# A change to a kernel

A Trainium2 kernel in raw Bass. Each change is traced through the code before it is run; then its result is given, and at the end why.

## The inputs

From the reference program:

~~~python
D_MODEL = 1024
BATCH = 1
SEQ = 512
DEPTH = 2
DEC_BATCH = 1
DEC_SEQ = 32
PAST_LEN = 128
CHUNK = 64
N_MIXERS = 2
N_POOL_LAYERS = (DEPTH + 1) // 2
N_ATTN_LAYERS = DEPTH // 2
POOL_WINDOWS = (2, 4, 8, 16)
N_POOL_GROUPS = 4
POOL_GROUP = D_MODEL // N_POOL_GROUPS
POOL_HIST = max(POOL_WINDOWS) - 1
N_HEADS = 16
HEAD_DIM = D_MODEL // N_HEADS
LEFT_CHUNKS = 8
BAND_CHUNKS = LEFT_CHUNKS + 1
REL_MAX = 256
N_REL = CHUNK + REL_MAX
N_GROUPS = 4
EXPERTS_PER_GROUP = 8
N_EXPERTS = N_GROUPS * EXPERTS_PER_GROUP
TOP_K = 2
D_EXPERT = D_MODEL // 2
MOE_BLOCK = 128
EPS = 1e-6
kernel_name = "streaming_pool_bandattn_hmoe"
f32 = jnp.float32
_drawn_inputs = setup_inputs
def setup_inputs(seed: int = 0) -> dict:
    key = jax.random.key(seed)
    ks = jax.random.split(key, 24)
    def nrm(k, shape, scale):
        return scale * jax.random.normal(k, shape, f32)
    kv_keep = min(LEFT_CHUNKS * CHUNK, PAST_LEN)
    return {
        "x_prompt": nrm(ks[0], (BATCH, SEQ, D_MODEL), 1.0),
        "x_sample": nrm(ks[1], (DEC_BATCH, DEC_SEQ, D_MODEL), 1.0),
        "cache_pool": nrm(ks[2], (N_POOL_LAYERS, DEC_BATCH, POOL_HIST, D_MODEL), 1.0),
        "cache_k": nrm(ks[3], (N_ATTN_LAYERS, DEC_BATCH, kv_keep, N_HEADS, HEAD_DIM), 1.0),
        "cache_v": nrm(ks[4], (N_ATTN_LAYERS, DEC_BATCH, kv_keep, N_HEADS, HEAD_DIM), 1.0),
        "norm_mix": 1.0 + nrm(ks[5], (DEPTH, D_MODEL), 0.02),
        "norm_ffn": 1.0 + nrm(ks[6], (DEPTH, D_MODEL), 0.02),
        "pool_w": nrm(ks[7], (N_POOL_LAYERS, N_POOL_GROUPS, POOL_GROUP, POOL_GROUP), POOL_GROUP ** -0.5),
        "pool_scale": 0.3 + nrm(ks[8], (N_POOL_LAYERS, D_MODEL), 0.05),
        "attn_w_qkv": nrm(ks[9], (N_ATTN_LAYERS, D_MODEL, 3 * D_MODEL), D_MODEL ** -0.5),
        "attn_w_o": nrm(ks[10], (N_ATTN_LAYERS, D_MODEL, D_MODEL), D_MODEL ** -0.5),
        "attn_q_gain": 1.0 + nrm(ks[11], (N_ATTN_LAYERS, HEAD_DIM), 0.02),
        "attn_k_gain": 1.0 + nrm(ks[12], (N_ATTN_LAYERS, HEAD_DIM), 0.02),
        "attn_rel_bias": nrm(ks[13], (N_ATTN_LAYERS, N_HEADS, N_REL), 0.1),
        "moe_w_r1": nrm(ks[14], (DEPTH, D_MODEL, N_GROUPS), D_MODEL ** -0.5),
        "moe_b_r1": nrm(ks[15], (DEPTH, N_GROUPS), 0.01),
        "moe_w_r2": nrm(ks[16], (DEPTH, N_GROUPS, D_MODEL, EXPERTS_PER_GROUP), D_MODEL ** -0.5),
        "moe_b_r2": nrm(ks[17], (DEPTH, N_GROUPS, EXPERTS_PER_GROUP), 0.01),
        "moe_w_gate": nrm(ks[18], (DEPTH, N_EXPERTS, D_MODEL, D_EXPERT), D_MODEL ** -0.5),
        "moe_w_up": nrm(ks[19], (DEPTH, N_EXPERTS, D_MODEL, D_EXPERT), D_MODEL ** -0.5),
        "moe_w_down": nrm(ks[20], (DEPTH, N_EXPERTS, D_EXPERT, D_MODEL), D_EXPERT ** -0.5),
    }
def setup_inputs(seed=0):
    import zlib
    import numpy as np
    out = dict(_drawn_inputs(seed))
    spreads = {}
    factors = {'attn_q_gain': 6.623, 'attn_k_gain': 3.13, 'moe_b_r1': 3.589, 'attn_rel_bias': 2.718}
    for name, (base, spread) in spreads.items():
        noise = np.random.default_rng([zlib.crc32(name.encode()), seed]).standard_normal(out[name].shape)
        drawn = base * np.exp(spread * noise) if base else spread * noise
        out[name] = __import__('jax').numpy.asarray(drawn.astype(out[name].dtype))
    for name, factor in factors.items():
        out[name] = (out[name] * factor).astype(out[name].dtype)
    return out
~~~

## The kernel

This version passes the check below. Parts that the changes do not touch are left out, as marked.

~~~python
from contextlib import ExitStack
import numpy as np
import concourse.bass as bass
from concourse import mybir
P = 128
F32 = mybir.dt.float32
F32R = mybir.dt.float32r
I32 = mybir.dt.int32
ALU = mybir.AluOpType
ACT = mybir.ActivationFunctionType
AX = mybir.AxisListType
EPS = 1e-6
POOL_WINDOWS = (2, 4, 8, 16)
HIST = max(POOL_WINDOWS) - 1
HALO = 16
BLK = 64
NEG = -1e30
PAD = 4096.0
# ... lines 19 to 24 stand in the diff
        a = np.asarray(a, np.float32)
        if a.ndim == 1:
            a = np.broadcast_to(a, (P, a.size))
        a = a.reshape(P, -1)
        at = sum(x.shape[1] for x in parts)
        cols[name] = (at, a.shape[1])
        parts.append(a)
    p = np.arange(P)
    put("before", p[:, None] < p[None, :])
    put("ones", np.ones((P, P)))
# ... lines 35 to 40 stand in the diff
        inside = (d >= 0) & (d < w)
        bands += [inside / np.float32(w) - np.eye(P),
                  inside / np.minimum(p + 1, w)[None, :].astype(np.float32) - np.eye(P)]
        put(f"band_halo{g}", ((d + P < w)[:, :HALO]) / np.float32(w))
        with_history = np.zeros((P, SS), np.float32)
# ... lines 46 to 48 left out
    tok = np.arange(NT)[None, :] * P + p[:, None]
# ... lines 50 to 63 left out
def encoder(nc, A, O, cols):
    S, D = A["x_prompt"].shape[1:]
    SS = A["x_sample"].shape[1]
    T = S + SS
    NT = -(-T // P)
    ROWS = [P] * (NT - 1) + [SS]
    assert S == (NT - 1) * P and SS == 32 and T == S + SS
    KT = D // P
    NH, HD = A["cache_k"].shape[3:]
    PAIRS = NH // 2
    KEEP = A["cache_k"].shape[2]
    L, NEXP, _, FE = A["moe_w_gate"].shape
    FT = FE // P
    NG = A["moe_w_r1"].shape[2]
    EPG = A["moe_w_r2"].shape[3]
    NR = NG + NEXP
# ... lines 80 to 82 left out
    PW = D // len(POOL_WINDOWS)
    XROWS = T
    SLOTS = 3
    QUARTERS = 4
    SLOT = KT * 512
    QUART = SLOT // QUARTERS
# ... lines 89 to 92 left out
    with ctx:
        def sb(name, shape, dt=F32):
            return ctx.enter_context(nc.sbuf_tensor(name, shape, dt))
        def sem(name):
            return ctx.enter_context(nc.semaphore(name))
        def per_layer(name):
            return [sem(f"{name}_{l}") for l in range(L)]
# ... lines 100 to 119 left out
        gain = sb("gain", [P, D])
# ... lines 121 to 126 left out
        rstd = sb("rstd", [P, 4, NT])
# ... lines 128 to 133 left out
        gcol_first = [sb(f"gcol_first{u}", [BLK, 1], I32) for u in range(2)]
        gcol = sb("gcol", [P, 1], I32)
        ps = ctx.enter_context(nc.psum_tensor("ps", [P, 8, 512], F32))
        def const(name, rows=P):
            at, n = cols[name]
            return cst[0:rows, at:at + n]
# ... lines 140 to 143 left out
        xg = nat[:, 0:D]
# ... lines 145 to 148 left out
        qk_flat = qk[:, :, :].rearrange("p a n -> p (a n)")
        qT = qk[:, 0, :].rearrange("p (c t) -> p c t", c=PAIRS)
        kT = qk[:, 1, :].rearrange("p (c t) -> p c t", c=PAIRS)
        rows_h = qk_flat[:, 0:NT * D].rearrange("p (i d) -> p i d", i=NT)
        at = NT * D
# ... lines 154 to 158 left out
        silu = nat[0:BLK, 4 * D:4 * D + FE]
# ... lines 160 to 164 left out
        att_gain = qk_flat[:, 2 * KT * T - 2 * D:2 * KT * T - D]
        pool_gain = qk_flat[:, 0:D]
# ... lines 167 to 173 stand in the diff
        FIRST = 2
        taken = {"nat": 2 * D, "qk": route_at}
        def scratch(where, *shape):
            n = int(np.prod(shape))
            flat = nat[:, :] if where == "nat" else qk_flat
# ... lines 179 to 209 left out
        r["S"] = nc.alloc_sbuf_tensor_at("slot_rows", [P, PT, BLK], F32R, offset=nat_at + 4 * D)[:, :, :]
        r["Vi"] = nc.alloc_sbuf_tensor_at("index_rows", [P, 2, NT, NB], F32R, offset=gain_at)[:, :, :, :]
# ... lines 212 to 222 stand in the diff
        IOTA = D - T
        iota = [ffn_gain[:, T:D], gain[:, T:T + T - IOTA]]
        assert P < IOTA < T and T + T - IOTA <= D
        hT_route = third_pair[:, 0, :].rearrange("p (k t) -> p k t", k=KT)
        oT = hT_route
# ... lines 228 to 232 left out
        rw_groups = xT_flat[:, 0:KT * NG]
        rw_experts = xT_flat[:, KT * NG:KT * NR].rearrange("p (g n) -> p g n", g=NG)
        early_rows = third_pair[:, 1, :]
        def route_row(i):
            a = early_rows[:, i * D:(i + 1) * D] if i < NT - 1 else xT_flat
            return a[0:ROWS[i], :]
# ... lines 239 to 245 left out
        BIASES = 3
# ... lines 247 to 260 left out
        consts_in = sem("consts_in")
# ... lines 262 to 268 stand in the diff
        gate_in = [sem(f"gate_in{s}") for s in range(BUFFERS)]
# ... lines 270 to 275 left out
        dve_own = sem("dve_own")
        std_ready = sem("std_ready")
        h_ready = sem("h_ready")
# ... lines 279 to 281 left out
        x_mixed = per_layer("x_mixed")
        rows_out = sem("rows_out")
        hT_ps = sem("hT_ps")
        hT_hi_sb = sem("hT_hi_sb")
        hT_sb = sem("hT_sb")
# ... lines 287 to 292 stand in the diff
        chosen = sem("chosen")
# ... lines 294 to 303 left out
        gcol_set = per_layer("gcol_set")
# ... lines 305 to 317 stand in the diff
        gu_ps = sem("gu_ps")
        y_ps = sem("y_ps")
        y_lo = per_layer("y_lo")
        y_hi = per_layer("y_hi")
# ... lines 322 to 379 left out
        def tok(i):
            return slice(i * P, i * P + ROWS[i])
# ... lines 382 to 392 left out
        XT_BANK, HT_BANK, GU_BANK, Y_BANK = 0, 1, 2, 3
        S_BANK, PT_BANK, OT_BANK, WO_BANK = 0, 4, 6, 7
# ... lines 395 to 401 stand in the diff
        PROMPT_UNITS = PAIRS * TILES
# ... lines 403 to 413 left out
        def turn(ph, i):
            return TILES - 1 - i if ph == 3 and i < TILES else i
# ... lines 416 to 432 left out
        def wait_product(eng, piece, i):
            if i < NT - 2:
                eng.wait_ge(raw_ps, piece * (NT - 2) + i + 1)
            elif i == NT - 2:
                eng.wait_ge(quarters_used, QUARTERS * (piece + 1))
# ... lines 438 to 444 stand in the diff
            return NT * (EXPERT_PAIRS - 2) + i + 1
        block = ctx.enter_context(nc.Block())
        @block.sync
        def _(sp):
            def load_x(i):
                sp.dma_start(x[0:ROWS[i], i, :], x_source(i)).then_inc(x_in[i], 16)
            load_x(0)
            sp.dma_start(cst[:, :], A["consts"]).then_inc(consts_in, 16)
# ... lines 453 to 461 stand in the diff
            def weights(w, e):
# ... lines 463 to 469 left out
            for l in range(L):
# ... lines 471 to 478 left out
                if l == 0:
                    load_gate(l, 1, 1)
                    load_up(l, 1, 1)
                    sp.wait_ge(x_mixed[0], NT)
# ... lines 483 to 486 left out
                else:
                    sp.wait_ge(att_y, 2 * NT)
                    load_gate(l, 1, 1)
                    load_up(l, 1, 1)
# ... lines 491 to 497 stand in the diff
                    sp.wait_ge(part_gu_ps, (QUARTERS - 1) * l + q + 1)
                    for to, w in ((gate_slots[0], wg), (up_slots[0], wu)):
                        sp.dma_start(to[:, part], weights(w, 3 + l * NEXP)[:, part]).then_inc(parts_in, 16)
                part = slice((QUARTERS - 1) * QUART, SLOT)
                sp.wait_ge(gu_ps, l * NEXP + 1)
                sp.dma_start(gate_slots[0][:, part], weights(wg, 3 + l * NEXP)[:, part]).then_inc(gate_in[0], 16)
                sp.dma_start(up_slots[0][:, part], weights(wu, 3 + l * NEXP)[:, part]).then_inc(up_in[0], 16)
# ... lines 505 to 544 left out
                if l == 0:
# ... lines 546 to 558 left out
                    for i in range(NT):
# ... lines 560 to 562 left out
                        sp.dma_start(dst, v_nat[0:ROWS[i], i, half]).then_inc(v_second_out, 16)
# ... lines 564 to 573 left out
        def _(pool):
            def load_router(l):
                pool.dma_start(rw_groups, A["moe_w_r1"][l].rearrange("(p k) g -> p (k g)", k=KT)).then_inc(router_in[l], 16)
# ... lines 577 to 582 stand in the diff
                return pool.indirect_dma_start(
                    out=out, out_offset=None, in_=xn_dram[l],
                    in_offset=bass.IndirectOffsetOnAxis(ap=cols, axis=0),
                    bounds_check=XROWS - 1, oob_is_err=False)
            def gather_pair(l, m):
# ... lines 588 to 592 left out
                rows_in(l, xg, gcol[:, :]).then_inc(gathered[l], 16)
            def experts(l):
                pool.wait_ge(x_mixed[l], NT)
# ... lines 596 to 598 left out
                pool.memset(xg, 0.0).then_inc(zeroed, 1)
# ... lines 600 to 606 stand in the diff
                gather_pair(l, 1)
# ... lines 608 to 610 left out
                with pool.If(n_ovf > 0):
                    pool.wait_ge(gathered[l], 16 * EXPERT_PAIRS)
                    pool.wait_ge(xT_ps[l], EXPERT_PAIRS + 1)
                    with pool.Fori(0, n_ovf) as j:
# ... lines 615 to 618 left out
                        rows_in(l, xg[0:BLK, :], gcol_first[0][:, :]).then_inc(o_gathered[l], 16)
# ... lines 620 to 633 stand in the diff
            pack_router(0)
# ... lines 635 to 639 left out
            for m in range(units):
                j, i = divmod(m, NT)
                n = ROWS[i]
                if m == 0:
                    pool.wait_ge(qk_gain_in, 32)
                    pool.tensor_scalar(qk_gain[:, 0, :], qk_gain[:, 0, :], float(HD) ** -0.5, None,
                                       ALU.mult).then_inc(gain_scaled, 1)
# ... lines 647 to 694 left out
        def _(act):
            own = [0]
            def link(ins):
                own[0] += 1
                ins.then_inc(act_own, 1)
                act.wait_ge(act_own, own[0])
            def root_mean_square(ph, i, out):
                n = ROWS[i]
                link(act.activation(out, x[0:n, i, :], ACT.Square, accum_out=ssq[0:n, ph, i:i + 1]))
                act.activation(std[0:n, ph, i:i + 1], ssq[0:n, ph, i:i + 1], ACT.Sqrt,
                               bias=const("eps", n), scale=1.0 / D).then_inc(std_ready, 1)
# ... lines 706 to 735 left out
            def delta_out(i):
# ... lines 737 to 741 left out
                act.activation(dT[i % 2][:, :, 0:n],
                               ps[:, b:b + 2, :].rearrange("p b (c t) -> p (b c) t", c=4)[:, :, 0:n],
                               ACT.Copy).then_inc(delta_sb, 1)
            def row_squares(l, i):
                act.wait_ge(x_mixed[l], turn(1 + 2 * l, i) + 1)
                root_mean_square(1 + 2 * l, i, route_row(i))
            def store_row(l, i):
                ph = 1 + 2 * l
                act.wait_ge(h_ready, ph * NT + turn(ph, i) + 1)
                act.dma_start(xn_dram[l][i * P:i * P + ROWS[i], :], route_row(i)).then_inc(xn_stored[l], 16)
            def first_chunks(l, i):
# ... lines 753 to 761 stand in the diff
                act.wait_ge(route_exp_in, l * 2 + 2)
# ... lines 763 to 766 left out
            act.dma_start(ffn_gain[:, :], A["norm_ffn"][0:1, :].broadcast_to((P, D))).then_inc(ffn_gain_in, 16)
# ... lines 768 to 771 left out
            for i in range(1, NT):
                row_squares(0, i - 1)
                if i + 1 < NT:
                    delta_out(i + 1)
                if i == 1:
# ... lines 777 to 790 stand in the diff
            def xT_pair(l, half):
                act.wait_ge(xT_ps[l], half + 3)
                act.activation(xT[:, 1, :], ps[:, Y_BANK, :], ACT.Copy).then_inc(xT_sb[l], 1)
                act.activation(xT[:, 0, :], ps[:, XT_BANK, :], ACT.Copy).then_inc(xT_sb[l], 1)
# ... lines 795 to 800 left out
            def y_out(l, j, v, pairs, stage, bank=Y_BANK):
# ... lines 802 to 804 left out
                act.activation(y_high[v], ps[:, bank, :], ACT.Copy).then_inc(y_hi[l], 1)
            def experts(l):
                xT_first(l, 0)
                def body(b, par, half, stage):
# ... lines 809 to 811 left out
                        hidT_out(l, b - 1)
# ... lines 813 to 819 stand in the diff
                        xT_pair(l, half)
# ... lines 821 to 823 left out
                with act.If(n_ovf > 0):
                    with act.Fori(0, n_ovf) as j:
                        act.wait_ge(o_pe[l], j * 4 + 1)
                        act.activation(xT[:, 0, :], ps[:, XT_BANK, :], ACT.Copy).then_inc(o_act[l], 1)
                        act.wait_ge(o_pe[l], j * 4 + 2)
                        act.activation(silu, ps[BLK:P, GU_BANK, :], ACT.Silu).then_inc(o_act[l], 1)
# ... lines 830 to 832 left out
                        act.activation(y_high[2], ps[:, Y_BANK, :], ACT.Copy).then_inc(o_act[l], 1)
# ... lines 834 to 840 stand in the diff
            route_exps(0)
            experts(0)
            for k in range(2):
                src = A["attn_q_gain" if k == 0 else "attn_k_gain"]
                act.dma_start(qk_gain[:, k, :], src[0:1, :].broadcast_to((P, HD))).then_inc(qk_gain_in, 16)
# ... lines 846 to 877 left out
            def head_roots(m):
# ... lines 879 to 881 left out
                act.activation(qstat[0:n, c + 8:c + 16], qstat[0:n, c:c + 8], ACT.Sqrt,
                               bias=const("eps", n), scale=1.0 / HD).then_inc(q_std, 1)
# ... lines 884 to 905 left out
            EARLY_HEADS = 2
            for j in range(QKV_PIECES):
# ... lines 908 to 926 left out
                if j < QKV_PIECES - 2:
                    done = EARLY_HEADS if j == 0 else 0
# ... lines 929 to 977 left out
            for t in range(UNITS + 4):
# ... lines 979 to 987 left out
                if t == UNITS:
                    load_sqrt_table()
                    act.wait_ge(act_own, own[0])
                    act.activation(std[:, 3, 1:TILES], ssq[:, 3, 1:TILES], ACT.Sqrt, bias=const("eps"),
                                   scale=1.0 / D).then_inc(std_ready, TILES - 1)
# ... lines 993 to 1008 stand in the diff
                act.wait_ge(z_sb[1], finished(i))
                dst = O[0][0, i * P:(i + 1) * P, :] if i < NT - 1 else O[1][0]
                act.dma_start(dst, x[0:ROWS[i], i, :]).then_inc(rows_out, 16)
        @block.vector
        def _(dve):
            own = [0]
            def link(ins):
                own[0] += 1
                ins.then_inc(dve_own, 1)
                dve.wait_ge(dve_own, own[0])
# ... lines 1019 to 1023 left out
            def normalise(ph, i, out, g):
                n = ROWS[i]
                dve.wait_ge(std_ready, ph * NT + turn(ph, i) + 1)
                link(V.reciprocal(rstd[0:n, ph, i:i + 1], std[0:n, ph, i:i + 1]))
                scaled_rows(ph, i, out, g)
# ... lines 1029 to 1033 left out
            def transpose_out(ph, i):
                n = ROWS[i]
                b = transposed_bank(ph, i)
                if i == NT - 1:
                    dve.wait_ge(hT_ps, (ph - 1) * NT + i + 1)
                    V.tensor_copy(hT_sample[:, KT // 2:KT, 0:SS],
                                  ps[:, b + 1, :].rearrange("p (c t) -> p c t", c=4)[:, :, 0:n]).then_inc(hT_sb, 1)
                    return
                dve.wait_ge(hT_hi_sb, (ph - 1) * NT + i + 1)
                V.tensor_tensor(hT_lo[:, :, tok(i)], ps[:, b:b + 2, :].rearrange("p b (c t) -> p (b c) t", c=4)[:, :, 0:n],
# ... lines 1044 to 1053 stand in the diff
                normalise(1 + 2 * l, i, route_row(i), ffn_gain)
            def last_chunks(l, i):
# ... lines 1056 to 1080 stand in the diff
                ph = 1 + 2 * l
                lg = r["logit"]
                if l == 0:
                    dve.wait_ge(rows_out, 32)
# ... lines 1085 to 1102 stand in the diff
                sx = (P, NT, NEXP)
                link(V.reduce_max(r["m1"], l1, AX.X))
                ins = V.tensor_tensor(r["d1"], l1, bc(r["m1"], sg, 2), ALU.subtract)
                ins.then_inc(route_exp_in, 1)
# ... lines 1107 to 1129 left out
                for k in range(2):
                    a4 = r[f"a{k}"].unsqueeze(2).broadcast_to((P, NT, NG, EPG))
                    ins = V.tensor_tensor(r["A"][:, k, :, :].rearrange("p i (g e) -> p i g e", g=NG), a4, oh4, ALU.mult)
# ... lines 1133 to 1135 left out
                V.tensor_tensor(r["first"].rearrange("p (k i) b -> p k i b", k=2), r["A"][:, :, :, 0:FIRST],
                                bc(token, (P, 2, NT, FIRST), 3), ALU.mult)
# ... lines 1138 to 1145 left out
                link(V.tensor_tensor(tmp[:, 0, :, :].rearrange("p (k i) e -> p k i e", k=2), r["A"],
                                     bc(ranks, (P, 2, NT, NEXP), 1), ALU.mult))
                link(V.reduce_sum(pos, tmp[:, 0, :, :], AX.X))
                V.tensor_tensor(r["S"], bc(pos, so, 2), bc(const("iota_slot"), so, 1),
                                ALU.is_equal).then_inc(slots_ready, 1)
# ... lines 1151 to 1179 left out
                V.tensor_tensor(r["S"], bc(r["slot"], so, 2), bc(const("iota_slot"), so, 1), ALU.is_equal)
# ... lines 1181 to 1213 left out
            def count_tokens():
                link(V.tensor_tensor_scan(out=iota[0][:, 0:P], data0=f32(counting[:, 1, :]), data1=f32(counting[:, 1, :]),
                                          initial=-1.0, op0=ALU.mult, op1=ALU.add))
                for first in range(P, T, P):
                    for part, at in ((iota[0], 0), (iota[1], IOTA)):
                        lo, hi = max(first, at), min(first + P, at + part.shape[1])
                        if lo < hi:
                            ins = V.tensor_scalar(part[:, lo - at:hi - at], iota[0][:, lo - first:hi - first],
# ... lines 1222 to 1243 left out
            def experts(l):
                def body(b, par, half, stage):
# ... lines 1246 to 1251 left out
                        count_tokens()
# ... lines 1253 to 1259 stand in the diff
                        dve.wait_ge(hidT_ps[l], b)
                    gated(b, silu, hidden).then_inc(hidden_sb[l], 1)
# ... lines 1262 to 1267 left out
                with dve.If(n_ovf > 0):
                    with dve.Fori(0, n_ovf) as j:
                        dve.wait_ge(o_act[l], j * 4 + 2)
                        gated(j + NEXP, silu, o_hidden_rows).then_inc(o_hidden[l], 1)
# ... lines 1272 to 1274 left out
                        for i in range(NT):
                            dve.wait_ge(o_z_ps[l], j * NT + (i + 1))
# ... lines 1277 to 1283 stand in the diff
                dve.wait_ge(hidT_ps[l], NEXP)
                one_hot(NEXP - 1, 3).then_inc(hot_set[l], 1)
                y_out(l, NEXP - 2, 2, EXPERT_PAIRS - 2, NEXP - 2)
                y_out(l, NEXP - 1, 3, EXPERT_PAIRS - 2, NEXP - 1, GU_BANK)
# ... lines 1288 to 1343 left out
            EARLY_HEADS = 2
            for j in range(QKV_PIECES):
# ... lines 1346 to 1353 left out
                if j < QKV_PIECES - 2:
                    done = EARLY_HEADS if j == 0 else 0
# ... lines 1356 to 1365 left out
            def biased(t):
# ... lines 1367 to 1374 left out
                for hd in range(unit_heads(t)):
                    bias = (bias_pair[t % BIASES][:, hd, 512 - n:512] if t < PROMPT_UNITS
# ... lines 1377 to 1394 left out
            def add_product(i, hf):
# ... lines 1396 to 1398 left out
                bank = WO_BANK if i < TILES else WO_SAMPLE_BANKS[hf]
                V.tensor_tensor(x[0:n, i, half], x[0:n, i, half], ps[0:n, bank, :],
                                ALU.add).then_inc(x_mixed[1] if hf == 1 else x_half, 1)
            for t in range(UNITS + 4):
# ... lines 1403 to 1410 left out
                if t == UNITS + 1:
                    dve.wait_ge(std_ready, 3 * NT + TILES - 1)
                    dve.wait_ge(ffn_gain_in, 32)
                    link(V.reciprocal(rstd[:, 3, 1:TILES], std[:, 3, 1:TILES]))
# ... lines 1415 to 1425 stand in the diff
            for i in range(NT):
                last_add(1, i)
        @block.tensor
        def _(pe):
            mm = nc.tensor.matmul
# ... lines 1431 to 1433 left out
            def split_product(out, x_hi, x_lo, w_h, w_l, start, stop):
                mm(out, x_hi, w_h, start=start, stop=False)
                mm(out, x_lo, w_h, start=False, stop=False)
                return mm(out, x_hi, w_l, start=False, stop=stop)
# ... lines 1438 to 1450 stand in the diff
                                               src[:, k, :], ident[0:n, 0:n])
                last.then_inc(hT_ps, 1)
# ... lines 1453 to 1457 left out
            def deltas(i):
                n = ROWS[i]
                pe.wait_ge(h_ready, i + 1)
                if i >= 2:
# ... lines 1462 to 1470 stand in the diff
                    out = ps[:, 2 * (i % 2) + c // 4, 128 * (c % 4):128 * (c % 4) + n]
                    if i == NT - 1:
                        rows = SS + HIST
                        last = mm(out, pool_h[0:rows, i, at], const(f"band_sample{g}", rows), start=True, stop=True)
# ... lines 1475 to 1482 left out
            for i in range(NT):
# ... lines 1484 to 1498 stand in the diff
                        last = mm(out, dT[i % 2][:, 2 * g + k, 0:n], band_w[:, 2 * g + k, :], start=(k == 0), stop=(k == 1))
# ... lines 1500 to 1534 stand in the diff
                mm(ps[:, 0, 0:NT * NEXP], counting[:, 0, :], M.rearrange("p i e -> p (i e)"), start=True, stop=True,
# ... lines 1536 to 1543 left out
                table(ps[0:BLK, FIRST_BANK, 0:FIRST], r["S"], r["first"]).then_inc(first_ps, 1)
# ... lines 1545 to 1599 left out
            def experts(l):
# ... lines 1601 to 1624 left out
                def body(b, par, half, s, turn, stage):
# ... lines 1626 to 1668 left out
                    if stage:
                        if par:
# ... lines 1671 to 1677 stand in the diff
                        pe.wait_ge(table_sb, l + 1)
# ... lines 1679 to 1944 left out
            for t in range(UNITS + 4):
# ... lines 1946 to 1951 left out
                if 0 <= t - 3 < UNITS:
# ... lines 1953 to 1958 stand in the diff
            experts(1)
_INS = ["x_prompt", "x_sample", "cache_pool", "cache_k", "cache_v", "norm_mix", "norm_ffn", "pool_w", "pool_scale",
        "attn_w_qkv", "attn_w_o", "attn_q_gain", "attn_k_gain", "moe_w_r1", "moe_b_r1", "moe_w_r2", "moe_b_r2",
        "moe_w_gate", "moe_w_up", "moe_w_down"]
def kernel(**inputs):
# ... lines 1964 to 1975 left out
    B, S, D = inputs["x_prompt"].shape
    SS = inputs["x_sample"].shape[1]
    T = S + SS
    NEXP = inputs["moe_w_gate"].shape[1]
    NG, _, EPG = inputs["moe_w_r2"].shape[1:]
# ... lines 1981 to 1983 left out
    consts, bands, cols = shape_constants(T, -(-T // P), NEXP + (2 * T - 1) // BLK, NEXP, EPG, NG)
    give("consts", consts)
    give("bands", bands)
    NH, HD = inputs["cache_k"].shape[3:]
# ... lines 1988 to 1994 left out
~~~

## The check

Each version is built for the chip and then run in the instruction-level simulator with its race detector on. The run must end, and the outputs must be finite and agree with the reference within bounds. A version can fail by a data race, a semaphore race, a deadlock, NaN or inf, wrong values, a read of memory that it has not written, or a refusal by the build. The simulator fills memory that was never written with NaN and refuses most reads of bytes that still belong to an earlier tile. The race detector takes semaphore waits and drains, with what follows from them, as order. Queue order serves between TensorE's matmuls and transposes, except in the row-tile case below; on another engine it does not order a compute instruction's write after an earlier compute instruction's read, whatever the distance. It also counts as data races, when nothing orders them, two engines on one PSUM bank and 32-partition quadrant, reads included; two matmuls from different row tiles of one tiling mode into one bank and quadrant; and two Pool instructions in which different Q7 cores both read or both write the same 16 partitions, the cores being counted from each operand's start partition. A wait on an engine's compute instruction covers its earlier compute instructions. Most reads of SBUF or PSUM bytes last written under another tensor's name are refused, padding included.

## Change 1, to the kernel above

~~~diff
--- before.py
+++ after.py
@@ -19,6 +19,7 @@
 CHUNK = 64
 REL_MAX = 256
 def shape_constants(T, NT, NB, NEXP, EPG, NG):
+    NR = NG + NEXP
     cols, parts = {}, []
     SS = T - (NT - 1) * P
     def put(name, a):
@@ -35,6 +36,7 @@
     put("ident", np.eye(P))
     put("flip", np.eye(P)[::-1])
     put("fold", p[:, None] % SS == np.arange(SS)[None, :])
+    put("both_groups", p[:, None] % (P // 2) == np.arange(NR)[None, :])
     d = p[None, :] - p[:, None]
     bands = []
     for g, w in enumerate(POOL_WINDOWS):
@@ -167,7 +169,6 @@
         pool_scale = qk_flat[:, D:2 * D]
         band_w = qk_flat[:, 3 * D:3 * D + 2 * PW * len(POOL_WINDOWS)].rearrange(
             "p (c n) -> p c n", c=2 * len(POOL_WINDOWS))
-        y_tmp = qk_flat[:, 3 * D + 2 * PW * len(POOL_WINDOWS):4 * D + 2 * PW * len(POOL_WINDOWS)]
         dT_at = 4 * D + 2 * PW * len(POOL_WINDOWS)
         dT = [qk_flat[:, dT_at + u * D:dT_at + (u + 1) * D].rearrange("p (c t) -> p c t", c=KT) for u in range(2)]
         assert dT_at + 2 * D <= 2 * KT * T
@@ -212,11 +213,13 @@
         r["tmp2"] = gain[:, PT * NB:PT * NB + max(PT * NB, OVF * NEXP)]
         assert PT * BLK <= D and PT * NB + max(PT * NB, OVF * NEXP) <= D
         r["bias"] = sb("router_bias", [P, NR])[:, :]
-        LOGIT_COLS = 104
+        LOGIT_COLS = P // 2
         rw_all = sb("rw", [P, KT * NR + LOGIT_COLS - NR])
         rw = rw_all[:, 0:KT * NR].rearrange("p (k c) -> p k c", k=KT)
+        router_gain = sb("router_gain", [P, KT])
         ffn_gain_at = -(-nc.sbuf_base // 32) * 32
         ffn_gain = sb("ffn_gain", [P, D])
+        logitsT = gain[:, 0:NT * P]
         r["tmp"] = ffn_gain[:, 0:max(2 * PT * NEXP, NEXP * STEPS, OVF * NEXP)]
         hot = [nc.alloc_sbuf_tensor_at(f"hot{u}", [P, T], F32R, offset=(ffn_gain_at, gain_at, xT_at, nat_at + 16 * D)[u])[:, :]
                for u in range(4)]
@@ -262,7 +265,7 @@
         bands_in = sem("bands_in")
         pool_gain_in = sem("pool_gain_in")
         pool_maps_in = sem("pool_maps_in")
-        pool_scale_in = sem("pool_scale_in")
+        maps_scaled = sem("maps_scaled")
         gain_in = sem("gain_in")
         router_in = per_layer("router_in")
         piece_in = [sem(f"piece_in{s}") for s in range(SLOTS)]
@@ -287,6 +290,8 @@
         xn_stored = per_layer("xn_stored")
         ffn_gain_in = sem("ffn_gain_in")
         rw_set = sem("rw_set")
+        logitsT_ps = sem("logitsT_ps")
+        logitsT_sb = sem("logitsT_sb")
         logit_ps = sem("logit_ps")
         route_exp_in = sem("route_exp_in")
         route_exp = sem("route_exp")
@@ -305,13 +310,13 @@
         hot_set = per_layer("hot_set")
         z_ps = per_layer("z_ps")
         z_sb = per_layer("z_sb")
-        first_in = per_layer("first_in")
+        first_in = sem("first_in")
         gathered = per_layer("gathered")
         xT_ps = per_layer("xT_ps")
         xT_sb = per_layer("xT_sb")
         hidT_ps = per_layer("hidT_ps")
         hidT_sb = per_layer("hidT_sb")
-        silu_sb = per_layer("silu_sb")
+        silu_sb = sem("silu_sb")
         hidden_sb = per_layer("hidden_sb")
         last_in = sem("last_in")
         last_down_in = sem("last_down_in")
@@ -395,7 +400,7 @@
         WO_SAMPLE_BANKS = (7, 5)
         RAW_BANKS, QKT_BANK = 6, 6
         QK_TILES = [(0, 1), (2, 3), (4,)]
-        LOGIT_BANKS, INDEX_BANK, TABLE_BANK = (6, 4), 1, 3
+        LOGITST_BANKS, LOGIT_BANK, INDEX_BANK, TABLE_BANK = ((6, 7), (4, 6)), 5, 1, 3
         FIRST_BANK, SPARE_BANK = 5, 4
         Z_BANKS = (4, 6)
         TILES = NT - 1
@@ -438,7 +443,23 @@
             else:
                 eng.wait_ge(sample_sum, piece + 1)
         def transposed_bank(ph, i):
-            return QKT_BANK if ph == 2 else 2 * (turn(ph, i) % 2)
+            if ph == 2:
+                return QKT_BANK
+            return 2 * ((turn(ph, i) + 1) % 2) if ph == 1 else 2 * (turn(ph, i) % 2)
+        ROUTE_PARTS = [range(NT - 2), range(NT - 2, NT)]
+        def route_tiles(l, part):
+            return [i for i in range(NT) if turn(1 + 2 * l, i) in ROUTE_PARTS[part]]
+        def route_cols(ph, i):
+            at = turn(ph, i) * P
+            return slice(at, at + ROWS[i])
+        def part_cols(part):
+            at = ROUTE_PARTS[part]
+            return slice(at[0] * P, min(T, (at[-1] + 1) * P))
+        def scale_maps(eng, groups):
+            first, last = 2 * groups[0], 2 * groups[-1] + 2
+            maps = band_w[:, first:last, :].rearrange("p (g k) n -> p g k n", k=2)
+            scale = pool_scale[:, first // 2 * PW:last // 2 * PW].rearrange("p (g n) -> p g n", n=PW)
+            return eng.tensor_tensor(maps, maps, scale.unsqueeze(2).broadcast_to((P, len(groups), 2, PW)), ALU.mult)
         EXPERT_PAIRS = NEXP // 2
         LAST_BANKS = (4, 6, 0, 2, 4)
         def finished(i):
@@ -453,9 +474,9 @@
             sp.dma_start(pool_gain, A["norm_mix"][0:1, :].broadcast_to((P, D))).then_inc(pool_gain_in, 16)
             sp.dma_start(gain[:, :], A["bands"]).then_inc(bands_in, 16)
             load_x(1)
+            sp.dma_start(pool_scale, A["pool_scale"][0:1, :].broadcast_to((P, D))).then_inc(pool_maps_in, 16)
             sp.dma_start(band_w, A["pool_w"][0].rearrange("g (k p) n -> p (g k) n", p=P)).then_inc(pool_maps_in, 16)
             load_x(2)
-            sp.dma_start(pool_scale, A["pool_scale"][0:1, :].broadcast_to((P, D))).then_inc(pool_scale_in, 16)
             load_x(3)
             load_x(4)
             sp.dma_start(pool_h[SS:SS + HIST, NT - 1, :], A["cache_pool"][0, 0]).then_inc(hist_in, 16)
@@ -491,7 +512,7 @@
                     sp.wait_ge(xn_stored[l], 16 * NT)
                 sp.wait_ge(logit_ps, 2 * (l + 1))
                 load_gate(l, 2, 2)
-                sp.wait_ge(first_in[l], 16)
+                sp.wait_ge(first_in, 16 * (l + 1))
                 load_up(l, 2, 2)
                 for q in range(QUARTERS - 1):
                     part = slice(q * QUART, (q + 1) * QUART)
@@ -577,6 +598,7 @@
                 for g in range(NG):
                     pool.dma_start(rw_experts[:, g, :],
                                    A["moe_w_r2"][l, g].rearrange("(p k) e -> p (k e)", k=KT)).then_inc(router_in[l], 16)
+                pool.dma_start(router_gain[:, :], A["norm_ffn"][l].rearrange("(p k) -> p k", k=KT)).then_inc(router_in[l], 16)
                 pool.dma_start(r["bias"][:, 0:NG], A["moe_b_r1"][l:l + 1, :].broadcast_to((P, NG))).then_inc(router_in[l], 16)
                 pool.dma_start(r["bias"][:, NG:NR], A["moe_b_r2"][l:l + 1].rearrange("o g e -> o (g e)").broadcast_to((P, NEXP))).then_inc(router_in[l], 16)
             def rows_in(l, out, cols):
@@ -600,7 +622,7 @@
                 pool.wait_ge(zeroed, l + 1)
                 pool.wait_ge(xn_stored[l], 16 * NT)
                 pool.wait_ge(gcol_set[l], 1)
-                rows_in(l, xg[0:BLK, :], gcol_first[0][:, :]).then_inc(first_in[l], 16)
+                rows_in(l, xg[0:BLK, :], gcol_first[0][:, :]).then_inc(first_in, 16)
                 pool.wait_ge(gcol_set[l], 2)
                 rows_in(l, xg[BLK:P, :], gcol_first[1][:, :]).then_inc(gathered[l], 16)
                 pool.wait_ge(table_sb, l + 1)
@@ -620,14 +642,21 @@
                         pool.wait_ge(o_pe[l], j * 4 + 2)
                         pool.sem_inc(wait_carrier, 1)
             def pack_router(l):
-                pool.wait_ge(router_in[l], 16 * (NG + 3))
-                pool.tensor_copy(rw[:, :, 0:NG], rw_groups.rearrange("p (k g) -> p k g", k=KT))
-                pool.tensor_copy(rw[:, :, NG:NR].rearrange("p k (g e) -> p g k e", g=NG),
-                                 rw_experts.rearrange("p g (k e) -> p g k e", k=KT)).then_inc(rw_set, 1)
+                pool.wait_ge(router_in[l], 16 * (NG + 4))
+                by = router_gain[:, :]
+                pool.tensor_tensor(rw[:, :, 0:NG], rw_groups.rearrange("p (k g) -> p k g", k=KT),
+                                   by.unsqueeze(2).broadcast_to((P, KT, NG)), ALU.mult)
+                for g in range(NG):
+                    last = pool.tensor_tensor(rw[:, :, NG + g * EPG:NG + (g + 1) * EPG],
+                                              rw_experts[:, g, :].rearrange("p (k e) -> p k e", k=KT),
+                                              by.unsqueeze(2).broadcast_to((P, KT, EPG)), ALU.mult)
+                last.then_inc(rw_set, 1)
             pool.memset(rw_all[:, KT * NR:], 0.0)
             pool.wait_ge(consts_in, 16)
             pool.tensor_copy(counting[:, 0, :], const("before"))
             pool.tensor_copy(counting[:, 1, :], const("ones"))
+            pool.wait_ge(pool_maps_in, 32)
+            scale_maps(pool, range(2, 4)).then_inc(maps_scaled, 1)
             pool.wait_ge(x_in[NT - 1], 16)
             pool.wait_ge(delta_ps, 1)
             load_router(0)
@@ -753,9 +782,19 @@
                 n = ROWS[i]
                 ph = 1 + 2 * l
                 act.wait_ge(hT_ps, (ph - 1) * NT + turn(ph, i) + 1)
-                act.activation(hT_route[:, 0:KT // 2, i * P:i * P + n],
+                act.activation(hT_route[:, 0:KT // 2, route_cols(ph, i)],
                                ps[:, transposed_bank(ph, i), :].rearrange("p (c t) -> p c t", c=4)[:, :, 0:n],
                                ACT.Copy).then_inc(hT_hi_sb, 1)
+            def sample_chunks(l):
+                first_chunks(l, NT - 1)
+                act.activation(hT_route[:, KT // 2:KT, route_cols(1 + 2 * l, NT - 1)],
+                               ps[:, transposed_bank(1 + 2 * l, NT - 1) + 1, :].rearrange("p (c t) -> p c t", c=4)[:, :, 0:SS],
+                               ACT.Copy).then_inc(hT_sb, 1)
+            def logitsT_out(l, part):
+                act.wait_ge(logitsT_ps, 2 * l + part + 1)
+                cols = part_cols(part)
+                act.activation(logitsT[:, cols], ps[:, LOGITST_BANKS[l][part], 0:cols.stop - cols.start],
+                               ACT.Copy).then_inc(logitsT_sb, 1)
             def route_exps(l):
                 act.wait_ge(route_exp_in, l * 2 + 1)
                 act.activation(r["e1"], r["d1"], ACT.Exp).then_inc(route_exp, 1)
@@ -777,14 +816,13 @@
                     act.wait_ge(h_ready, NT)
                     act.dma_start(O[2][0, 0], pool_h[P - HIST:P, NT - 2, :]).then_inc(rows_out, 16)
                     act.dma_start(O[3][0, 0], pool_h[SS - HIST:SS, NT - 1, :]).then_inc(rows_out, 16)
-                if i >= 2:
-                    store_row(0, i - 2)
-                    first_chunks(0, i - 2)
-            for i in range(NT - 1, NT + 1):
-                if i < NT:
-                    row_squares(0, i)
+                first_chunks(0, i - 1)
                 store_row(0, i - 1)
-                first_chunks(0, i - 1)
+            row_squares(0, NT - 1)
+            logitsT_out(0, 0)
+            sample_chunks(0)
+            store_row(0, NT - 1)
+            logitsT_out(0, 1)
             def xT_first(l, b):
                 act.wait_ge(xT_ps[l], b + 1)
                 act.activation(xT[:, b, :], ps[:, XT_BANK, :], ACT.Copy).then_inc(xT_sb[l], 1)
@@ -813,7 +851,7 @@
                     act.wait_ge(gu_ps, b + (l * NEXP + 1))
                     if stage:
                         act.wait_ge(hidden_sb[l], b)
-                    act.activation(silu, ps[BLK:P, GU_BANK, :], ACT.Silu).then_inc(silu_sb[l], 1)
+                    act.activation(silu, ps[BLK:P, GU_BANK, :], ACT.Silu).then_inc(silu_sb, 1)
                     if stage == 0:
                         xT_first(l, 1)
                     elif par:
@@ -834,7 +872,7 @@
                 hidT_out(l, NEXP - 2)
                 act.wait_ge(gu_ps, (l + 1) * NEXP)
                 act.wait_ge(hidden_sb[l], NEXP - 1)
-                act.activation(silu, ps[BLK:P, GU_BANK, :], ACT.Silu).then_inc(silu_sb[l], 1)
+                act.activation(silu, ps[BLK:P, GU_BANK, :], ACT.Silu).then_inc(silu_sb, 1)
                 hidT_out(l, NEXP - 1, hidT_last)
                 y_out(l, NEXP - 2, 2, EXPERT_PAIRS - 2, NEXP - 2)
                 y_out(l, NEXP - 1, 3, EXPERT_PAIRS - 2, NEXP - 1, GU_BANK)
@@ -993,16 +1031,19 @@
             oT_out(UNITS - 1)
             for i in range(TILES - 1, 0, -1):
                 store_row(1, i)
+            first_chunks(1, TILES - 1)
             row_squares(1, 0)
             for hf in range(2):
                 wo_stack_out(hf)
-            first_chunks(1, TILES - 1)
+            first_chunks(1, TILES - 2)
+            row_squares(1, NT - 1)
+            first_chunks(1, TILES - 3)
+            sample_chunks(1)
             store_row(1, 0)
-            row_squares(1, NT - 1)
-            for i in range(TILES - 2, -1, -1):
-                first_chunks(1, i)
+            logitsT_out(1, 0)
+            first_chunks(1, 0)
             store_row(1, NT - 1)
-            first_chunks(1, NT - 1)
+            logitsT_out(1, 1)
             route_exps(1)
             experts(1)
             for i in range(NT):
@@ -1044,10 +1085,13 @@
                                 f32(hT_hi[:, :, tok(i)]), ALU.subtract).then_inc(hT_sb, 1)
             V.memset(spare[:, 0:1], 1.0).then_inc(spare_set, 1)
             V.memset(xT_flat, 0.0).then_inc(spare_set, 1)
+            link(V.memset(rstd[:, :, :], 1.0))
             dve.wait_ge(pool_gain_in, 16)
             for i in range(NT):
                 normalise(0, i, pool_h[0:ROWS[i], i, :], pool_gain)
-            dve.wait_ge(pool_scale_in, 16)
+                if i == 1:
+                    dve.wait_ge(pool_maps_in, 32)
+                    scale_maps(V, range(2)).then_inc(maps_scaled, 1)
             def row_normalised(l, i):
                 if i == 0:
                     dve.wait_ge(ffn_gain_in, 16 * (l + 1))
@@ -1056,25 +1100,19 @@
                 n = ROWS[i]
                 ph = 1 + 2 * l
                 dve.wait_ge(hT_ps, (ph - 1) * NT + turn(ph, i) + 1)
-                V.tensor_copy(hT_route[:, KT // 2:KT, i * P:i * P + n],
+                V.tensor_copy(hT_route[:, KT // 2:KT, route_cols(ph, i)],
                               ps[:, transposed_bank(ph, i) + 1, :].rearrange("p (c t) -> p c t", c=4)[:, :, 0:n]
                               ).then_inc(hT_sb, 1)
             for i in range(NT):
                 n = ROWS[i]
                 dve.wait_ge(pool_y, i + 1)
                 b = 4 + 2 * (i % 2)
-                link(V.tensor_tensor(y_tmp[0:n, :], ps[0:n, b:b + 2, :].rearrange("p b c -> p (b c)"),
-                                     pool_scale[0:n, :], ALU.mult))
-                ins = V.tensor_tensor(x[0:n, i, :], x[0:n, i, :], y_tmp[0:n, :], ALU.add)
+                ins = V.tensor_tensor(x[0:n, i, :], x[0:n, i, :], ps[0:n, b:b + 2, :].rearrange("p b c -> p (b c)"), ALU.add)
                 ins.then_inc(x_mixed[0], 1)
                 dve.wait_ge(x_mixed[0], i + 1)
+                row_normalised(0, i)
                 if i + 1 < NT:
-                    if i >= 1:
-                        last_chunks(0, i - 1)
-                    row_normalised(0, i)
-            last_chunks(0, NT - 2)
-            row_normalised(0, NT - 1)
-            last_chunks(0, NT - 1)
+                    last_chunks(0, i)
             def bc(a, shape, axis):
                 return a.unsqueeze(axis).broadcast_to(shape)
             def route(l):
@@ -1085,18 +1123,14 @@
                 else:
                     dve.wait_ge(v_out, 16 * NT)
                     dve.wait_ge(v_second_out, 16 * NT)
-                link(V.memset(lg, 0.0))
-                full = NT - 1
-                if l == 1:
-                    for i in (1, 0, full):
-                        last_chunks(1, i)
-                dve.wait_ge(logit_ps, 2 * l + 1)
-                V.tensor_tensor(lg[:, 0:full, :],
-                                ps[:, LOGIT_BANKS[l], 0:full * LOGIT_COLS].rearrange("p (i c) -> p i c", i=full)[:, :, 0:NR],
-                                bc(r["bias"], (P, full, NR), 1), ALU.add)
-                dve.wait_ge(logit_ps, 2 * l + 2)
-                link(V.tensor_tensor(lg[0:SS, full, :], ps[0:SS, LOGIT_BANKS[l] + 1, 0:NR], r["bias"][0:SS, :],
-                                     ALU.add))
+                lg_ps = ps[:, LOGIT_BANK, 0:NT * NR].rearrange("p (i c) -> p i c", i=NT)
+                for part in range(2):
+                    tiles = route_tiles(l, part)
+                    n, by = len(tiles), tiles[1] - tiles[0]
+                    at = slice(tiles[0], tiles[-1] + 1, by)
+                    dve.wait_ge(logit_ps, 2 * l + part + 1)
+                    link(V.tensor_tensor(lg[:, at, :], lg_ps[:, at, :], bc(rstd[:, ph, at], (P, n, NR), 2), ALU.mult))
+                    link(V.tensor_tensor(lg[:, at, :], lg[:, at, :], bc(r["bias"], (P, n, NR), 1), ALU.add))
                 l1 = lg[:, :, 0:NG]
                 sg = (P, NT, NG)
                 se = (P, NT, EPG)
@@ -1253,7 +1287,7 @@
                     if not par and stage >= 2:
                         one_hot(b - 2, 0)
                         one_hot(b - 1, 1).then_inc(hot_set[l], 1)
-                    dve.wait_ge(silu_sb[l], b + 1)
+                    dve.wait_ge(silu_sb, b + (l * NEXP + 1))
                     if stage == 0:
                         dve.wait_ge(table_sb, l + 1)
                     else:
@@ -1277,7 +1311,7 @@
                             if i == NT - 1:
                                 one_hot(NEXP - 4, 0)
                             add_rows(i, Z_BANKS[i % 2]).then_inc(o_z_sb[l], 1)
-                dve.wait_ge(silu_sb[l], NEXP)
+                dve.wait_ge(silu_sb, (l + 1) * NEXP)
                 dve.wait_ge(hidT_ps[l], NEXP - 1)
                 gated(NEXP - 1, silu, hidden).then_inc(hidden_sb[l], 1)
                 one_hot(NEXP - 2, 2).then_inc(hot_set[l], 1)
@@ -1415,11 +1449,13 @@
                 if t > UNITS:
                     i = TILES - 1 - (t - UNITS - 1)
                     scaled_rows(3, i, route_row(i), ffn_gain)
-            normalise(3, 0, route_row(0), ffn_gain)
             last_chunks(1, TILES - 1)
+            last_chunks(1, TILES - 2)
             add_product(NT - 1, 0)
             add_product(NT - 1, 1)
-            last_chunks(1, TILES - 2)
+            last_chunks(1, TILES - 3)
+            normalise(3, 0, route_row(0), ffn_gain)
+            last_chunks(1, 0)
             normalise(3, NT - 1, route_row(NT - 1), ffn_gain)
             route(1)
             experts(1)
@@ -1438,13 +1474,16 @@
             def transposes(ph, i):
                 n = ROWS[i]
                 at = turn(ph, i)
-                pe.wait_ge(h_ready, ph * NT + at + 1)
+                if ph == 2:
+                    pe.wait_ge(h_ready, ph * NT + at + 1)
+                else:
+                    pe.wait_ge(x_mixed[ph // 2], at + 1)
                 behind = 1 if ph == 2 else 2
                 if at >= behind:
                     pe.wait_ge(hT_hi_sb, (ph - 1) * NT + at - behind + 1)
                     pe.wait_ge(hT_sb, (ph - 1) * NT + at - behind + 1)
                 b = transposed_bank(ph, i)
-                row = rows_h[0:n, i, :] if ph == 2 else route_row(i)
+                row = rows_h[0:n, i, :] if ph == 2 else x[0:n, i, :]
                 src = row.rearrange("p (c k) -> p k c", k=KT)
                 for k in range(KT):
                     last = nc.tensor.transpose(ps[:, b + k // 4, 128 * (k % 4):128 * (k % 4) + n],
@@ -1462,9 +1501,9 @@
                     pe.wait_ge(delta_sb, i - 1)
                 if i == NT - 1:
                     pe.wait_ge(hist_in, 16)
-                if i >= 4:
-                    pe.wait_ge(hT_hi_sb, i - 3)
-                    pe.wait_ge(hT_sb, i - 3)
+                if i >= 3:
+                    pe.wait_ge(hT_hi_sb, i - 2)
+                    pe.wait_ge(hT_sb, i - 2)
                 for c in range(KT):
                     g = c * P // PW
                     at = slice(c * P, (c + 1) * P)
@@ -1484,15 +1523,13 @@
                 if i + 1 < NT:
                     deltas(i + 1)
                 if i == 0:
-                    pe.wait_ge(pool_maps_in, 16)
+                    pe.wait_ge(maps_scaled, 2)
                 if i == NT - 1:
                     pe.wait_ge(rw_set, 1)
                 n = ROWS[i]
                 pe.wait_ge(delta_sb, i + 1)
-                if i >= 2:
-                    transposes(1, i - 2)
-                if i >= 2:
-                    pe.wait_ge(x_mixed[0], i - 1)
+                if i >= 1:
+                    transposes(1, i - 1)
                 for g in range(len(POOL_WINDOWS)):
                     out = ps[0:n, 4 + 2 * (i % 2) + g // 2, PW * (g % 2):PW * (g % 2 + 1)]
                     for k in range(2):
@@ -1500,35 +1537,41 @@
                 last.then_inc(pool_y, 1)
             def route(l):
                 ph = 1 + 2 * l
-                def logits(i):
-                    n = ROWS[i]
-                    pe.wait_ge(hT_hi_sb, (ph - 1) * NT + turn(ph, i) + 1)
-                    pe.wait_ge(hT_sb, (ph - 1) * NT + turn(ph, i) + 1)
-                    bank, at = LOGIT_BANKS[l] + (i == NT - 1), i % (NT - 1) * LOGIT_COLS
+                def logits_by_column(part):
+                    done = (ph - 1) * NT + ROUTE_PARTS[part][-1] + 1
+                    pe.wait_ge(hT_hi_sb, done)
+                    pe.wait_ge(hT_sb, done)
+                    cols = part_cols(part)
                     for k in range(KT):
-                        last = mm(ps[0:n, bank, at:at + LOGIT_COLS], hT_route[:, k, tok(i)],
-                                  rw_all[:, k * NR:k * NR + LOGIT_COLS], start=(k == 0), stop=(k == KT - 1))
-                    if i == NT - 1 or i == (NT - 2 if l == 0 else 0):
-                        last.then_inc(logit_ps, 1)
+                        at = k % 2 * LOGIT_COLS
+                        last = mm(ps[at:at + LOGIT_COLS, LOGITST_BANKS[l][part], 0:cols.stop - cols.start],
+                                  rw_all[:, k * NR:k * NR + LOGIT_COLS], hT_route[:, k, cols],
+                                  start=(k < 2), stop=(k >= KT - 2))
+                    last.then_inc(logitsT_ps, 1)
+                def logits(part):
+                    pe.wait_ge(logitsT_sb, 2 * l + part + 1)
+                    for i in route_tiles(l, part):
+                        at = turn(ph, i) * P
+                        last = mm(ps[:, LOGIT_BANK, i * NR:(i + 1) * NR], logitsT[:, at:at + P], const("both_groups"),
+                                  start=True, stop=True)
+                    last.then_inc(logit_ps, 1)
                 pe.wait_ge(rw_set, l + 1)
                 if l == 0:
                     pe.wait_ge(x_mixed[0], NT - 1)
-                    for i in range(NT - 2):
-                        logits(i)
-                    transposes(ph, NT - 2)
-                    logits(NT - 2)
+                    logits_by_column(0)
                     transposes(ph, NT - 1)
-                    logits(NT - 1)
+                    logits(0)
                 else:
-                    transposes(ph, TILES - 1)
+                    transposes(ph, TILES - 2)
                     for hf in range(2):
                         sample_fold(hf)
-                    for i in range(TILES - 2, -1, -1):
-                        transposes(ph, i)
-                        logits(i + 1)
+                    transposes(ph, TILES - 3)
+                    transposes(ph, 0)
+                    logits_by_column(0)
                     transposes(ph, NT - 1)
                     logits(0)
-                    logits(NT - 1)
+                logits_by_column(1)
+                logits(1)
                 keep_busy(6, 0, ident, some)
                 pe.wait_ge(chosen, l + 1)
                 M = r["M"]
@@ -1671,7 +1714,7 @@
                             pe.wait_ge(xT_sb[l], b + 2)
                         down_block(b - 1, (s - 1) % BUFFERS, turn - (s == 0), stage - 1)
                 keep_busy(6, SPARE_BANK, ident, some)
-                pe.wait_ge(first_in[l], 16)
+                pe.wait_ge(first_in, 16 * (l + 1))
                 block_transposes(0).then_inc(xT_ps[l], 1)
                 for b in range(BLOCKS_PEELED):
                     if b == 1:
@@ -1953,6 +1996,7 @@
                     values(t - 3)
                 if products_at(t) is not None:
                     tile_product(*products_at(t))
+            transposes(3, TILES - 1)
             for hf in range(2):
                 sample_product(hf)
             route(1)
~~~

### Trace

1. The hunks in order.
- Constants: `both_groups` [128, 36] is added.
- `y_tmp` is dropped. `LOGIT_COLS` goes 104 to 64, `router_gain` [P, 8] is new, `logitsT = gain[:, 0:640]`.
- Semaphores: `pool_scale_in` becomes `maps_scaled`; `logitsT_ps`/`logitsT_sb` are new; `first_in` and `silu_sb` become single counters.
- Banks: `LOGIT_BANKS = (6, 4)` becomes `LOGITST_BANKS = ((6, 7), (4, 6))`, `LOGIT_BANK = 5`.
- Helpers: `transposed_bank`, `ROUTE_PARTS` (turns 0-2 and 3-4), `part_cols`, `scale_maps`.
- SP: `pool_scale` counts on `pool_maps_in`.
- Pool: multiplies router weights by the gain and scales half of `band_w`.
- ACT: `sample_chunks`, `logitsT_out`, new order in both layers.
- DVE: `rstd` memset, map scaling, direct add from PSUM, new logit evacuation in `route`, new order at the end.
- PE: transposes read `x`; logits are formed by column, then turned back by `both_groups`.

2. Space and constants. `rw` loses 40 columns (160 bytes); `cst` gains 144 bytes and `router_gain` 32, so about 16 bytes are added. Slice k = 7 of `rw_all` is 252:316, and the tensor is 288 + 28 = 316 wide. Rows 36 to 63 of a half hold another k's weights, but `both_groups` has zeros there. This closes.

3. Pool packing. DMAs on `router_in`: 1 + 4 + 1 + 2 = 8, and the wait is 16 * (4 + 4). Every operand starts at partition 0, so each Q7 core stays on its own 16 partitions. Layout `(p k)` of `router_gain` matches the weights and the transposes' `"p (c k) -> p k c"`. Map scaling: Pool takes groups 2-3, DVE 0-1, both after `pool_maps_in` 32; PE waits `maps_scaled` 2, which needs both increments. Closed.

4. Pool-layer banks. `deltas(j)` uses 2*(j%2); `transposes(1, i)` uses 2*((i+1)%2). In PE trip i = 2, `deltas(3)` takes bank 2, where `transposes(1, 0)` went; it waits `hT_hi_sb` and `hT_sb` at 1. `deltas(4)` takes bank 0 after `transposes(1, 1)` and waits 2. `transposes(1, 3)` in trip 4 takes bank 0, last used by `deltas(4)`, after `delta_sb` 5. The removed `x_mixed[0]` wait of i-1 is covered by the transposes' wait of i. Closed.

5. Does layer 0 deadlock? ACT trip 4: `row_squares(0, 3)` needs `x_mixed` 4, then `first_chunks(0, 3)` needs `hT_ps` 4, which PE gives in trip 4 before its last `pool_y`. DVE trip 3 needs `std_ready`, already issued, then `hT_ps` 4. `logitsT_out(0, 0)` needs `logitsT_ps` 1, which needs both `hT` counters at 3. `transposes(1, 4)` needs `x_mixed` 5. No cycle.

6. Layer 1. PE: turn 0, sample products, turn 1, folds, turns 2 and 3, column logits, sample. `transposes(3, 4)` needs `hT` counters of 13, given by turns 0-2. ACT runs `sample_chunks(1)` at `hT_ps` 15 before `first_chunks(1, 0)`, and PE does not need turn 3 until `logits_by_column(1)` waits 15. No cycle among printed lines. The banks of `sample_product` are left out, so the move of turn 1 ahead of the folds cannot be checked.

7. `hT_sb` now has two incrementers. In layer 0 ACT's fifth follows `hT_ps` 5, hence `x_mixed` 5, hence DVE's fourth. In layer 1 ACT's sample increment and DVE's `last_chunks(1, 0)` are unordered, values 14 and 15 in either order. Can a wait be met by different ones? The waits are 11, 12, 13 and 15; 13 is met before ACT's increment can occur, and 15 needs all. Closed.

8. Sample padding. `logits` reads `logitsT[:, 512:640]` and only 512:544 is written. In layer 0 the rest holds `bands`, loaded over `gain[:, :]` under that name, finite. `rstd` rows 32 to 127 hold 1.0 from the linked memset. The passing version left zeros in these logit rows, giving ties in every group, so something downstream has to discard them; those lines are left out. In layer 1 the write of 544:640 is left out too, apart from `iota[1]` at 544:608 under `gain`.

9. Column logits. Outputs sit at partitions 0:64 and 64:128 of one bank, both column tiles with all 128 rows contracted. `start=(k < 2)` clears one half's quadrants at k = 0 and the other's at k = 1; the Trainium skill's PSUM page makes the zero region bank by quadrant, so neither clears the other. Bank 6 in layer 0 was freed by `x_mixed` 4. Closed.

10. The turned-back logits. PE writes `ps[:, LOGIT_BANK, i * NR:(i + 1) * NR]`, bank 5 for all five tiles. Layer 0, `logits(0)`: tiles 0, 1, 2 in columns 0:108, then `logit_ps` becomes 1. `logits(1)`: tiles 3, 4 in columns 108:180, then 2. Each `start=True` clears only bits, and no tile accumulates, so the values survive. Bank 5 was free: `transposes(1, 4)` waited `x_mixed` 5.

11. DVE's side of bank 5. With part = 0, `dve.wait_ge(logit_ps, 2 * l + part + 1)` passes at 1, then `V.tensor_tensor(lg[:, at, :], lg_ps[:, at, :], ...)` reads bank 5 on all 128 partitions. Question: does anything hold `logits(1)` until that read ends? After `logits(0)`, PE waits `hT_hi_sb` 5, `hT_sb` 5 and `logitsT_sb` 2. The fifth `hT_sb` comes from ACT's `sample_chunks(0)`. `logitsT_sb` 2 comes from `logitsT_out(0, 1)`, whose ACT predecessor `store_row(0, 4)` waits `h_ready` 10, DVE's `normalise(1, 4)`. That precedes `route(0)` on DVE, so it covers nothing inside it. The `link` after the read increments `dve_own`, which PE does not wait on here.

12. In the other direction, DVE's part-0 read waits only for `logit_ps` 1, and `logits(1)` comes after that increment. So PE's write of columns 108:180 and DVE's read of columns 0:108 are unordered, in the same bank and all four quadrants. The Trainium skill's PSUM page says a collision does not need the same bytes: disjoint columns of one bank and quadrant collide. The check counts it as a race.

13. Does layer 1 repeat it? `logits(1)` waits `logitsT_sb` 4, after `store_row(1, 4)` at `h_ready` 20, DVE's `normalise(3, NT - 1)`, again before `route(1)`. The same race. The replaced code put the two parts in `LOGIT_BANKS[l]` and `LOGIT_BANKS[l] + 1`, two banks.

14. Merged counters. `first_in` waits 16*(l+1) and `silu_sb` waits b + 32l + 1 match increments of 1 and 32 per layer. Closed.

15. Ranking: the bank-5 conflict stands first; it is met in layer 0, and no wait orders the pair on any schedule. The padding and the hidden banks of `sample_product` are only open points and come later or depend on unseen lines. The forecast is a data race: PE's second logit write against DVE's read of the first part in PSUM bank 5.

Verdict before the run: it fails with a data race (chance of passing: 6 in 100).

### Result

The version failed with a data race.

~~~text
PsumBankConflict: PSUM bank conflict (core 0): PE WRITE(ps) and the earlier DVE READ(ps) both use PSUM bank 5, partitions 0-31, and nothing orders them: the earlier instruction is DVE instruction #34 and engine PE is only synchronized with DVE instructions through #33.
Prior Instruction I-1926 : DVE TensorTensor wait:S[logit_ps]>=1 out=[dt.float32@nat_set+3004:[[5120, 128], [1, 108]]] in=[dt.float32@ps_set+2560:[[4096, 128], [1, 108]], dt.float32@rstd_set+5:[[20, 128], [1, 3], [0, 36]]] op=AluOpType.mult  update:S[dve_own]++1
Current Instruction I-3585 :  PE Matmult wait:S[logitsT_sb]>=2 out=[dt.float32@ps_set+2668:[[4096, 128], [1, 36]]] in=[dt.float32@cst_set+544:[[948, 128], [1, 36]], dt.float32@gain_set+384:[[1024, 128], [1, 128]]] start_tensor_calc=True stop_tensor_calc=True tile_size=(128, 128) tile_position=(0, 0) 
~~~

## Trying a fix

Steps 10 to 13 found it. I-1926 is DVE's part-0 read behind `logit_ps` 1; I-3585 is PE's `logits(1)` write behind `logitsT_sb` 2, at column 108 of `LOGIT_BANK` 5. The two parts need separate banks, in both layers. Bank 4 keeps DVE's early read.

~~~diff
--- before.py
+++ after.py
@@ -401,5 +401,5 @@
         RAW_BANKS, QKT_BANK = 6, 6
         QK_TILES = [(0, 1), (2, 3), (4,)]
-        LOGITST_BANKS, LOGIT_BANK, INDEX_BANK, TABLE_BANK = ((6, 7), (4, 6)), 5, 1, 3
+        LOGITST_BANKS, LOGIT_BANKS, INDEX_BANK, TABLE_BANK = ((6, 7), (4, 6)), (5, 4), 1, 3
         FIRST_BANK, SPARE_BANK = 5, 4
         Z_BANKS = (4, 6)
@@ -1124,6 +1124,6 @@
                     dve.wait_ge(v_out, 16 * NT)
                     dve.wait_ge(v_second_out, 16 * NT)
-                lg_ps = ps[:, LOGIT_BANK, 0:NT * NR].rearrange("p (i c) -> p i c", i=NT)
                 for part in range(2):
+                    lg_ps = ps[:, LOGIT_BANKS[part], 0:NT * NR].rearrange("p (i c) -> p i c", i=NT)
                     tiles = route_tiles(l, part)
                     n, by = len(tiles), tiles[1] - tiles[0]
@@ -1553,5 +1553,5 @@
                     for i in route_tiles(l, part):
                         at = turn(ph, i) * P
-                        last = mm(ps[:, LOGIT_BANK, i * NR:(i + 1) * NR], logitsT[:, at:at + P], const("both_groups"),
+                        last = mm(ps[:, LOGIT_BANKS[part], i * NR:(i + 1) * NR], logitsT[:, at:at + P], const("both_groups"),
                                   start=True, stop=True)
                     last.then_inc(logit_ps, 1)
~~~

DVE reads bank 5 while PE writes bank 4, so the pair no longer meets. In layer 0 bank 4 is free after `x_mixed` 5, which `transposes(1, 4)` awaited. In layer 1 it held the first column logits, which ACT has read by `logitsT_sb` 4. The next printed uses of bank 4 follow `chosen`. Remaining risk: the padding of tile 4 in left-out routing lines, and the moved transposes beside the left-out sample product. Chance of passing: 77 in 100.

The patched version passed the check.

The pass confirms that separate banks for the two parts end the conflict in the simulator; the patched version was not run on a chip. It cures the fault and adds no wait, so DVE's part-0 read may still overlap `logits(1)`. It gives up packing all five tiles into one bank. Another place to mend is DVE's wait: `logit_ps` at `2 * l + 2` before either read, which gives up that overlap.

## Why change 1 failed

The deciding rule is the check's one-bank, one-quadrant rule. The Trainium skill's PSUM page supports it: such accesses, when they overlap in time, raise `PSUM_COLLISION` even at disjoint columns, and readers mostly get wrong data. A chip would therefore be harmed if the two overlapped (not run). The kernel before the change used `LOGIT_BANKS[l]` and `LOGIT_BANKS[l] + 1`, two banks.

The trace in hindsight. Steps 11 and 12 decided it, and the message confirms that PE had no order past DVE #33. The layer 1 repeat in step 13 was not run on its own, and the patched version separates those banks too. Step 5's "both `hT` counters at 3" holds: `ROUTE_PARTS[0][-1] + 1` is 3. Step 8's tie-handling and step 6's `sample_product` banks rested on left-out lines. The patched version changes only the logit banks, so its pass closes both doubts for the simulator.

To carry over. When results that were evacuated from two PSUM banks are packed into one, check that the second group's TensorE writes and the other engine's read of the first group are ordered, either way round, wherever they share a 32-partition quadrant: disjoint columns of one bank and quadrant still conflict.
